# A change to a kernel

A Trainium2 kernel in raw Bass for eight cores. Each change is traced through the code before it is run; then its result is given, and at the end why.

## The inputs

From the reference program:

~~~python
D_MODEL = 1024
BATCH = 8
SEQ = 2048
DEPTH = 2
N_META = 16
BLOCK = 128
META_PAD = BLOCK - N_META
HEAD_DIM = 64
ROPE_THETA = 10000.0
NORM_EPS = 1e-6
NEG_INF = -1e30
SWA_HEADS = D_MODEL // (2 * HEAD_DIM)
SWA_KV_HEADS = SWA_HEADS // 4
SWA_GROUP = SWA_HEADS // SWA_KV_HEADS
SWA_WINDOW = 128
SWA_WIDTH = SWA_HEADS * HEAD_DIM
SWA_KV_WIDTH = SWA_KV_HEADS * HEAD_DIM
CONV_CHANNELS = D_MODEL // 2
CONV_WIDTH = 31
CONV_LN_EPS = 1e-5
SB_HEADS = D_MODEL // HEAD_DIM
SB_WIDTH = SB_HEADS * HEAD_DIM
AB_SPLITS = (SWA_WIDTH, SWA_KV_WIDTH, SWA_KV_WIDTH, SWA_WIDTH, 2 * CONV_CHANNELS, CONV_CHANNELS)
AB_IN = sum(AB_SPLITS)
AB_MIX = SWA_WIDTH + CONV_CHANNELS
SB_SPLITS = (SB_WIDTH, SB_WIDTH, SB_WIDTH, SB_WIDTH)
SB_IN = sum(SB_SPLITS)
N_EVEN = (DEPTH + 1) // 2
N_ODD = DEPTH // 2
def setup_inputs(seed: int = 0) -> dict:
    key = jax.random.key(seed)
    ks = jax.random.split(key, 16)
    f32 = jnp.float32
    nrm = lambda k, s: jax.random.normal(k, s, dtype=f32)
    return {
        "x": nrm(ks[0], (BATCH, SEQ, D_MODEL)),
        "meta_tokens": nrm(ks[1], (N_META, D_MODEL)),
        "ab_pre_norm": 1.0 + 0.05 * nrm(ks[2], (N_EVEN, D_MODEL)),
        "ab_w_in": nrm(ks[3], (N_EVEN, D_MODEL, AB_IN)) * D_MODEL ** -0.5,
        "ab_sinks": nrm(ks[4], (N_EVEN, SWA_HEADS)),
        "ab_conv_w": nrm(ks[5], (N_EVEN, CONV_WIDTH, CONV_CHANNELS)) * CONV_WIDTH ** -0.5,
        "ab_conv_b": 0.02 * nrm(ks[6], (N_EVEN, CONV_CHANNELS)),
        "ab_conv_ln_g": 1.0 + 0.05 * nrm(ks[7], (N_EVEN, CONV_CHANNELS)),
        "ab_conv_ln_b": 0.02 * nrm(ks[8], (N_EVEN, CONV_CHANNELS)),
        "ab_w_pw2": nrm(ks[9], (N_EVEN, CONV_CHANNELS, CONV_CHANNELS)) * CONV_CHANNELS ** -0.5,
        "ab_w_out": nrm(ks[10], (N_EVEN, AB_MIX, D_MODEL)) * AB_MIX ** -0.5,
        "ab_post_norm": 1.0 + 0.05 * nrm(ks[11], (N_EVEN, D_MODEL)),
        "sb_pre_norm": 1.0 + 0.05 * nrm(ks[12], (N_ODD, D_MODEL)),
        "sb_w_in": nrm(ks[13], (N_ODD, D_MODEL, SB_IN)) * D_MODEL ** -0.5,
        "sb_w_out": nrm(ks[14], (N_ODD, SB_WIDTH, D_MODEL)) * SB_WIDTH ** -0.5,
        "sb_post_norm": 1.0 + 0.05 * nrm(ks[15], (N_ODD, D_MODEL)),
    }
~~~

## The kernel

This version passes the check below. Parts that the changes do not touch are left out, as marked.

~~~python
import numpy as np
from contextlib import ExitStack
import concourse.bass as bass
import concourse.mybir as mybir
from concourse.bass_utils import run_bass_kernel_spmd
F32 = mybir.dt.float32
BF16 = mybir.dt.bfloat16
AF = mybir.ActivationFunctionType
ALU = mybir.AluOpType
D = 1024
T = 2176
NB = 17
PAD = 112
SEQ = 2048
NEG = -240000.0
NEG_SB = -30000.0
NOC = 22
W0C = NOC * 128
EPS = 1e-6
C_K, C_V, C_Q, C_GLU, C_GA, C_GB = 0, 1, 2, 6, 14, 18
W0_PARTS = [(0, 2), (2, 6), (6, 10), (10, 14), (14, 18), (18, 22)]
K_ID, K_TRI, K_COMP, K_ONES, K_ONE, K_ID32 = 0, 128, 256, 384, 512, 576
K_SBM = 608
NCB = K_SBM + 512
D_L0M = NCB
NCD = NCB + 256
V_GPRE0, V_GPRE1, V_CW, V_CB, V_LNG, V_LNB = 0, 8, 16, 16 + 128, 16 + 132, 16 + 136
V_META1, V_META0, V_SINK = 156, 157, 158
NVEC = 162
R_GPOST0, R_GPOST1 = 0, 1024
NROW = 2048
class Engine:
    def __init__(self, e):
        self.e = e
        self.seen = {}
    def wait_ge(self, sem, value):
        if value > self.seen.get(sem.name, 0):
            self.seen[sem.name] = value
            self.e.wait_ge(sem, value)
class Arena:
    def __init__(self, ap, nwords):
        self.ap = ap
        self.n = nwords
        self.off = 0
    def f32(self, n):
        assert self.off + n <= self.n, ('SBUF arena overflow', self.off, n, self.n)
        a = self.ap[:, self.off:self.off + n]
        self.off += n
        return a
    def bf16(self, n):
        w = (n + 1) // 2
        return self.f32(w).bitcast(BF16)
    def mark(self):
        return self.off
    def reset(self, m):
        self.off = m
CH = [(0, 4), (4, 4), (8, 4), (12, 3), (15, 2)]
NCH = len(CH)
NT = [1, 2] + [3] * 15
SC = [sum(NT[:n]) for n in range(NB + 1)]
CHUNK_OF = [c for c, (_, nb) in enumerate(CH) for _ in range(nb)]
LAST_MAIN = NCH - 2
def lo_of(c):
    return PAD if c == 0 else 0
def slot_conv(c):
    return 3 * CH[c][1]
def slot_ln(c):
    return 3 * CH[c][1] + 4
def slot_pw(c):
    return 3 * CH[c][1] + 8
def slot_out(c):
    return 3 * CH[c][1] + 12
STEPS = [(j, m) for j in range(8) for m in range(j + 1, -1, -1)]
NS = len(STEPS)
CARRY = [sum(1 for _, m in STEPS[:i] if m > 0) for i in range(NS + 1)]
GROUPS = ([('g', n) for n in range(3)] + [('q', n) for n in range(3)] + [('k', n) for n in range(3)] + [('v', m) for m in range(7)]
          + [('v', 7), ('g', 3), ('q', 3), ('k', 3), ('k', 4), ('v', 8)])
NG = len(GROUPS)
NEARLY = 16
UNITS = [(k, hf) for k, (kind, n) in enumerate(GROUPS) for hf in ((0, 1) if kind in 'gq' or (kind == 'k' and n < 4) else (2,))]
UNIT0 = 2
GATES_EV = 18
def col0(i):
    j, m = STEPS[i]
    return 128 if m == j + 1 else 0
def carried(g):
    return CARRY[NS] * (g // NS) + CARRY[g % NS]
def blocks_of(k):
    kind, n = GROUPS[k]
    return {'g': 4 * n + 5, 'q': 4 * n + 5, 'k': min(4 * n + 4, NB), 'v': min(2 * n + 2, NB)}[kind]
def nslots(it):
    if it < 0:
        return 30
    return slot_out(it) + 2 * CH[it][1] if it < NCH else 11
# ... lines 95 to 122 left out
MAIN = {it: main_items(it) for it in range(-1, NCH + 1)}
def ahead(it, s, d):
    return [i for kind, i in (MAIN[it][s + d] if s + d < len(MAIN[it]) else []) if kind == 'T']
def in_slot(it, s, kind, i):
    return 0 <= s < len(MAIN[it]) and (kind, i) in MAIN[it][s]
def out_blocks(it, s):
    found = []
    for c, t in ((it - 1, s + nslots(it - 1)), (it, s)):
        if 0 <= c < NCH:
            for k in range(CH[c][1]):
                off = t - slot_out(c) - 2 * k
                if 0 <= off <= 9:
                    found.append((c, k, off))
    return found
OUT_BANKS = [(6, 7), (2, 3), (4, 5), (6, 7)]
ITS = [(it, s) for it in range(-1, NCH + 1) for s in range(nslots(it))]
MAIN_BANK = {}
for _it, _s in ITS:
    for _k, _off in [(k, off) for c, k, off in out_blocks(_it, _s) if off == 6]:
        MAIN_BANK[_it, _s, 'T1', _k] = len(MAIN_BANK) % 2
    for _kind, _i in MAIN[_it][_s]:
        MAIN_BANK[_it, _s, _kind, _i] = len(MAIN_BANK) % 2
def build():
    nc = bass.Bass('TRN2', target_bir_lowering=False, dynamic_dma_scratch_size=4096)
    dt = lambda name, shape, kind='ExternalInput': nc.dram_tensor(name, shape, F32, kind=kind).ap()
# ... lines 148 to 160 left out
    x1d = nc.dram_tensor('x1d', [3, 128, 8, 512], BF16, kind='Internal').ap()
    w0_r = w0_d.rearrange('(k p) n -> p k n', p=128)
    rope3 = rope_d.rearrange('p (k n) -> p k n', k=2)
    with ExitStack() as st:
        NW = 56220
        arena_t = st.enter_context(nc.sbuf_tensor('arena', [128, NW], F32))
        ps = st.enter_context(nc.psum_tensor('ps', [128, 4096], F32))
        A = Arena(arena_t, NW)
        def sem(name):
            return st.enter_context(nc.semaphore(name))
        def bank(i):
            return ps[:, i * 512:(i + 1) * 512]
        def bankbf(i):
            return ps[:, i * 512:(i + 1) * 512].bitcast(BF16)
        cst = A.bf16(NCB)
        vecs = A.f32(NVEC)
        rows = A.f32(D)
# ... lines 178 to 180 left out
        ors = A.f32(33)
# ... lines 182 to 234 left out
        mixT1 = A.bf16(8 * SEQ).rearrange('p (k n) -> p k n', k=8)
        qT1s.append(A.bf16(SEQ))
        kT1s.append(A.bf16(9 * 256).rearrange('p (m r k) -> p m r k', m=9, r=2))
        v1s.append(A.bf16(9 * 256).rearrange('p (m r d) -> p m r d', m=9, r=2))
        gT1 = A.bf16(SEQ)
        e_sb = [A.f32(1024).rearrange('p (s r q) -> p s r q', s=2, r=2) for _ in range(4)]
        sx = [A.f32(512).rearrange('p (s q) -> p s q', s=2) for _ in range(2)]
        sp = [A.bf16(512).rearrange('p (s q) -> p s q', s=2) for _ in range(2)]
        a_sb = [A.bf16(1024).rearrange('p (s r q) -> p s r q', s=2, r=2) for _ in range(3)]
        wout1 = A.bf16(8 * D).rearrange('p (k n) -> p k n', k=8)
        hr1 = [A.f32(D) for _ in range(4)]
        ptmp1 = [A.f32(512) for _ in range(2)]
        junk1 = A.bf16(D)
        d_cst, d_mask, d_vecs, d_rows, d_cs = sem('d_cst'), sem('d_mask'), sem('d_vecs'), sem('d_rows'), sem('d_cs')
        d_w0 = [sem('d_w0_%d' % i) for i in range(len(W0_PARTS))]
        d_wpw2, d_wout0, d_wout1, d_out = sem('d_wpw2'), sem('d_wout0'), sem('d_wout1'), sem('d_out')
        d_w1 = [sem('d_w1_%d' % i) for i in range(2)]
        d_xin = [sem('d_xin%d' % i) for i in range(2)]
        d_hl = [sem('d_hl%d' % i) for i in range(3)]
        d_hs = [sem('d_hs%d' % i) for i in range(3)]
        d_us = sem('d_us')
        d_x1s = [sem('d_x1s%d' % i) for i in range(2)]
        d_x1l = [sem('d_x1l%d' % i) for i in range(3)]
        d_hr = [sem('d_hr%d' % i) for i in range(4)]
# ... lines 259 to 266 left out
                                                           sem('s_ln'), sem('s_r'), sem('s_mixa'))
        s_cv, s_y, s_st, s_mean, s_msq, s_var, s_lnv, s_rstd, s_zc, s_z = (
            sem('s_cv'), sem('s_y'), sem('s_st'), sem('s_mean'), sem('s_msq'), sem('s_var'), sem('s_lnv'), sem('s_rstd'),
            sem('s_zc'), sem('s_z'))
        s_cact, s_pw, s_mixc = sem('s_cact'), sem('s_pw'), sem('s_mixc')
        s_op, s_osq, s_oss, s_ome, s_ors, s_oe, s_hadd = (sem('s_op'), sem('s_osq'), sem('s_oss'), sem('s_ome'), sem('s_ors'),
                                                          sem('s_oe'), sem('s_hadd'))
        s_sq1, s_me1, s_rs1, s_xs1, s_xT1, s_xn1 = (sem('s_sq1'), sem('s_me1'), sem('s_rs1'), sem('s_xs1'), sem('s_xT1'),
                                                    sem('s_xn1'))
        s_pj, s_ev, s_gate = sem('s_pj'), sem('s_ev'), sem('s_gate')
        s_pad = sem('s_pad')
        s_z1, s_e, s_t, s_s, s_sp, s_P, s_cy, s_X, s_a, s_o, s_mix = (
            sem('s_z1'), sem('s_e'), sem('s_t'), sem('s_s'), sem('s_sp'), sem('s_P'), sem('s_cy'), sem('s_X'), sem('s_a'),
            sem('s_o'), sem('s_mix'))
        def dims(c):
            b0, nb = CH[c]
            return b0, nb, lo_of(c), nb * 128
        def sync_program(e):
            sp_ = Engine(e)
            def load_x(b):
                if b == 0:
                    sp_.wait_ge(s_zx, 1)
                    e.dma_start(out=xin[0][PAD:128, :], in_=meta_d).then_inc(d_xin[0], 16)
                elif b < NB:
                    sp_.wait_ge(s_xs, b - 1)
                    e.dma_start(out=xin[b % 2], in_=x_d[(b - 1) * 128:b * 128, :]).then_inc(d_xin[b % 2], 16)
            def load_residual(b):
                if b == 0:
                    sp_.wait_ge(s_zh, 1)
                    e.dma_start(out=hres[0][PAD:128, :], in_=meta_d).then_inc(d_hl[0], 16)
                else:
                    sp_.wait_ge(s_xs1, b - 2)
                    sp_.wait_ge(d_hs[b % 3], 16 * (b // 3))
                    e.dma_start(out=hres[b % 3], in_=x_d[(b - 1) * 128:b * 128, :]).then_inc(d_hl[b % 3], 16)
            def load_tables(c):
                b0, nb, lo, nt = dims(c)
                sp_.wait_ge(s_rope, 5 * c)
                e.dma_start(out=cs[:, :, 0:nt], in_=rope3[:, :, b0 * 128:b0 * 128 + nt]).then_inc(d_cs, 16)
            def shift_copies(c):
                b0, nb, lo, nt = dims(c)
                sp_.wait_ge(s_u, 4 * c + 4)
                sp_.wait_ge(s_halo, c + 1)
                sp_.wait_ge(s_cv, 4 * c)
                for s in range(4):
                    for q in range(4):
                        e.dma_start(out=ustack[32 * s:32 * s + 32, q:16:4, 0:nt - lo + 28],
                                    in_=ubuf[32 * q:32 * q + 32, :, s:s + nt - lo + 28]).then_inc(d_us, 16)
# ... lines 314 to 316 left out
            load_tables(0)
            e.dma_start(out=rows, in_=rows_d[:, R_GPOST0:R_GPOST0 + D]).then_inc(d_rows, 16)
            for it, s in ITS:
                for b in ahead(it, s, 0):
# ... lines 321 to 325 left out
                for c, k, off in out_blocks(it, s):
# ... lines 327 to 329 left out
                    if off == 3:
                        sp_.wait_ge(s_hadd, 2 * b + 2)
                        e.dma_start(out=hd[b * 128:(b + 1) * 128, :], in_=hres[b % 3]).then_inc(d_hs[b % 3], 16)
                    if off == 7 and b < 12:
                        sp_.wait_ge(s_xn1, b + 1)
                        e.dma_start(out=x1d[b // 4][:, :, b % 4 * 128:b % 4 * 128 + 128],
                                    in_=x1s[b % 2].rearrange('p (k n) -> p k n', k=8)).then_inc(d_x1s[b % 2], 16)
                if (it, s) == (NCH - 1, 0):
                    sp_.wait_ge(s_pgb, 4 * NCH)
                    sp_.wait_ge(d_x1s[0], 16 * 6)
                    sp_.wait_ge(d_x1s[1], 16 * 6)
                    for t in range(3):
                        e.dma_start(out=xnT1[:, :, 512 * t:512 * t + 512], in_=x1d[t]).then_inc(d_x1l[t], 16)
            sp_.wait_ge(s_oe, 2 * NB)
            e.dma_start(out=rows, in_=rows_d[:, R_GPOST1:R_GPOST1 + D]).then_inc(d_rows, 16)
            sp_.wait_ge(s_xn1, NB)
            for i in range(3):
                sp_.wait_ge(d_hs[i], 16 * len(range(i, NB, 3)))
            for b in range(1, NB + 4):
                if b >= 5:
                    sp_.wait_ge(s_hadd, 2 * NB + 2 * (b - 4))
                    e.dma_start(out=out_d[(b - 5) * 128:(b - 4) * 128, :], in_=hr1[b % 4]).then_inc(d_out, 16)
                if b < NB:
                    if b >= 5:
                        sp_.wait_ge(d_out, 16 * (b - 4))
                    e.dma_start(out=hr1[b % 4], in_=hd[b * 128:(b + 1) * 128, :]).then_inc(d_hr[b % 4], 16)
            sp_.wait_ge(d_out, 16 * (NB - 1))
        def pool_program(e):
            po = Engine(e)
            e.dma_start(out=cst, in_=cst_d[:, 0:NCB]).then_inc(d_cst, 16)
# ... lines 360 to 367 left out
            e.dma_start(out=wout0, in_=wout0_d.rearrange('(k p) n -> p k n', p=128)).then_inc(d_wout0, 16)
            po.wait_ge(s_mh, 1)
            def inverse_rms(b):
                po.wait_ge(s_sq, b + 1)
                e.tensor_scalar(out=rs0[:, b:b + 1], in0=ss0[:, b:b + 1], scalar1=EPS, scalar2=None, op0=ALU.add).then_inc(s_me, 1)
                po.wait_ge(s_me, b + 1)
                e.tensor_tensor(out=rs0[:, b:b + 1], in0=rs0[:, b:b + 1], in1=mhalf, op=ALU.pow).then_inc(s_rs, 1)
            def inverse_rms_out(n):
                po.wait_ge(s_osq, 2 * n + 2)
                e.tensor_tensor(out=osum[:, n:n + 1], in0=ostat[:, 2 * n:2 * n + 1], in1=ostat[:, 2 * n + 1:2 * n + 2],
                                op=ALU.add).then_inc(s_oss, 1)
                po.wait_ge(s_oss, n + 1)
                e.tensor_scalar(out=osum[:, n:n + 1], in0=osum[:, n:n + 1], scalar1=EPS, scalar2=None, op0=ALU.add).then_inc(s_ome, 1)
                po.wait_ge(s_ome, n + 1)
                e.tensor_tensor(out=ors[:, n:n + 1], in0=osum[:, n:n + 1], in1=mhalf, op=ALU.pow).then_inc(s_ors, 1)
            def mix_attention(n):
                c = CHUNK_OF[n]
                b0, nb, lo, nt = dims(c)
                q0 = lo if n == 0 else 0
                w = 128 - q0
                bi = n - b0
                po.wait_ge(s_og, n + 1)
                po.wait_ge(s_r, n + 1)
                po.wait_ge(s_op, 2 * b0)
                e.tensor_tensor(out=mixT[:, 0:4, bi * 128 + q0:bi * 128 + 128],
                                in0=og[:, 0:4 * w].rearrange('p (i q) -> p i q', i=4),
                                in1=den[:, 0:4 * w].rearrange('p (i q) -> p i q', i=4), op=ALU.mult).then_inc(s_mixa, 1)
            inverse_rms(0)
            inverse_rms(1)
            for it, s in ITS:
# ... lines 398 to 407 left out
                for c, k, off in out_blocks(it, s):
# ... lines 409 to 417 left out
                    if off == 4:
                        po.wait_ge(s_sq1, b + 1)
                        e.tensor_scalar(out=rs1[:, b:b + 1], in0=ss1[:, b:b + 1], scalar1=EPS, scalar2=None,
                                        op0=ALU.add).then_inc(s_me1, 1)
                        po.wait_ge(s_me1, b + 1)
                        e.tensor_tensor(out=rs1[:, b:b + 1], in0=rs1[:, b:b + 1], in1=mhalf, op=ALU.pow).then_inc(s_rs1, 1)
                for kind, i in MAIN[it][s]:
                    c = it + 1
                    if kind in 'kq':
                        b0, nb, lo, nt = dims(c)
                        r = 5 * c + (0 if kind == 'k' else i + 1)
                        po.wait_ge(s_rope, r + 1)
                        if kind == 'k':
                            dst = kT[:, b0 * 128 + lo:b0 * 128 + nt]
                        else:
                            po.wait_ge(s_sc, SC[CH[c - 2][0] + CH[c - 2][1]] if c >= 2 else 0)
                            dst = qTs[c % 2][:, i, lo:nt]
                        e.tensor_tensor(out=dst, in0=ropeA[:, 0:nt - lo], in1=ropeB[:, 0:nt - lo], op=ALU.add).then_inc(s_radd, 1)
                for b in ahead(it, s, 2):
                    inverse_rms(b)
                if (it, s) == (NCH - 1, 0):
                    po.wait_ge(s_pgb, 4 * NCH)
                    po.wait_ge(s_xs, NB)
                    for c in range(2):
                        e.dma_start(out=w1b[c], in_=w1_d[c].rearrange('(k p) n -> p k n', p=128)).then_inc(d_w1[c % 2], 16)
                    e.memset(kT1s[0][:, 8, :, 64:128], 0.0).then_inc(s_pad, 1)
                    e.memset(v1s[0][:, 8, :, :], 0.0).then_inc(s_pad, 1)
            po.wait_ge(s_xn1, NB)
            po.wait_ge(s_hadd, 2 * NB)
            e.memset(kT1s[1][:, 8, :, 64:128], 0.0).then_inc(s_pad, 1)
            e.memset(v1s[1][:, 8, :, :], 0.0).then_inc(s_pad, 1)
            for i in range(3):
                po.wait_ge(d_hs[i], 16 * len(range(i, NB, 3)))
            e.dma_start(out=wout1, in_=wout1_d.rearrange('(k p) n -> p k n', p=128)).then_inc(d_wout1, 16)
            def pair_sum(g):
                c0 = col0(g % NS)
                po.wait_ge(s_t, g + 1)
                po.wait_ge(s_sp, g - 1)
                e.tensor_tensor(out=sx[g % 2][:, :, c0:256], in0=e_sb[g % 4][:, :, 0, c0:256], in1=e_sb[g % 4][:, :, 1, c0:256],
                                op=ALU.add).then_inc(s_s, 1)
            for g in range(8 * NS):
                pair_sum(g)
                if g % NS == UNIT0 + len(UNITS) and g // NS < 6:
                    c = g // NS + 2
                    po.wait_ge(s_pj, NG * c)
                    e.dma_start(out=w1b[c % 2], in_=w1_d[c].rearrange('(k p) n -> p k n', p=128)).then_inc(d_w1[c % 2], 16)
            for b in range(1, NB):
                inverse_rms_out(NB + b - 1)
                for half in range(2):
                    po.wait_ge(d_hr[b % 4], 16 * ((b - 1) // 4 + 1))
                    po.wait_ge(s_oe, 2 * (NB + b - 1) + half + 1)
                    hs = hr1[b % 4][:, half * 512:(half + 1) * 512]
                    e.tensor_tensor(out=hs, in0=hs, in1=ptmp1[half], op=ALU.add).then_inc(s_hadd, 1)
        def pe_program(e):
            pe = Engine(e)
            freed = []
            def rotate():
                if len(freed) >= 2:
                    s, v = freed[-2]
                    pe.wait_ge(s, v)
                return len(freed) % 2
            def transposes(src, bk):
                for kc in range(8):
                    m_ = e.transpose(out=bankbf(bk)[:, kc * 128:(kc + 1) * 128], in_=src[:, kc * 128:(kc + 1) * 128], identity=ident)
                return m_
            def proj(c, bk, oc):
                b0, nb, lo, nt = dims(c)
                pe.wait_ge(s_xn, b0 + nb)
                for i, (a, z) in enumerate(W0_PARTS):
                    if a <= oc < z:
                        pe.wait_ge(d_w0[i], 16)
                for kc in range(8):
                    m_ = e.matmul(out=bank(bk)[:, 0:nt - lo], lhsT=w0[:, kc, oc * 128:(oc + 1) * 128],
                                  rhs=xnTs[c % 2][:, kc, lo:nt], start=kc == 0, stop=kc == 7)
                return m_
# ... lines 493 to 583 left out
            def statistics(c, i):
                lo, nt = dims(c)[2:]
                pe.wait_ge(s_y, 8 * c + 2 * i + 2)
                if i == 0:
                    n = CH[c][0] + CH[c][1]
                    pe.wait_ge(s_den, n)
                    pe.wait_ge(s_og, n)
                e.matmul(out=bank(6)[:, 0:nt - lo], lhsT=ones512, rhs=ybf[i % 2][:, 0:nt - lo], start=i == 0, stop=i == 3)
                e.matmul(out=bank(7)[:, 0:nt - lo], lhsT=ones512, rhs=ysq[i % 2][:, 0:nt - lo], start=i == 0,
                         stop=i == 3).then_inc(s_st, 1)
            def convolution(c, i):
                b0, nb, lo, nt = dims(c)
                pe.wait_ge(d_us, 256 * (c + 1))
                pe.wait_ge(s_cw, 16)
                pe.wait_ge(s_p, SC[b0 + nb])
                for t in range(8):
                    for q in range(4):
                        m_ = e.matmul(out=bank(2 + i)[32 * q:32 * q + 32, 0:nt - lo], lhsT=cw[:, 4 * i + q, t, :],
                                      rhs=ustack[:, 4 * i + q, 4 * t:4 * t + nt - lo], start=t == 0, stop=t == 7,
                                      skip_group_check=True)
                m_.then_inc(s_cv, 1)
            def second_pointwise(c, oc):
                lo, nt = dims(c)[2:]
                pe.wait_ge(d_wpw2, 16)
                pe.wait_ge(s_zc, 4 * c + 4)
                for kc in range(4):
                    pe.wait_ge(s_cact, 4 * c + kc + 1)
                    m_ = e.matmul(out=bank(2 + oc)[:, 0:nt - lo], lhsT=wpw2[:, kc, oc * 128:(oc + 1) * 128], rhs=cact[:, kc, 0:nt - lo],
                                  start=kc == 0, stop=kc == 3)
                m_.then_inc(s_pw, 1)
# ... lines 614 to 628 left out
            def project(c, k, hf, bk):
                kind, n = GROUPS[k]
                pe.wait_ge(d_w1[c % 2], 16 * (c // 2 + 1))
                if c == 0:
                    for t in range(3):
                        pe.wait_ge(d_x1l[t], 16 if blocks_of(k) > 4 * t else 0)
                    pe.wait_ge(s_xn1, blocks_of(k) if blocks_of(k) > 12 else 0)
                if kind == 'v':
                    nk = 128 if n < 8 else 64
                    for r in range(2):
                        for kc in range(8):
                            m_ = e.matmul(out=bank(bk)[0:nk, r * 128:(r + 1) * 128],
                                          lhsT=xnT1[:, kc, 256 * n + r:256 * n + 2 * nk:2], rhs=w1b[c % 2][:, kc, 256:384],
                                          start=kc == 0, stop=kc == 7)
                    m_.then_inc(s_pj, 1)
                    return
                col, b0, nb = {'q': (0, 1 + 4 * n, 4), 'k': (128, 4 * n, 4 if n < 4 else 1), 'g': (384, 1 + 4 * n, 4)}[kind]
                for kc in [range(0, 4), range(4, 8), range(8)][hf]:
                    m_ = e.matmul(out=bank(bk)[:, 0:128 * nb], lhsT=w1b[c % 2][:, kc, col:col + 128], rhs=xnT1[:, kc, b0 * 128:(b0 + nb) * 128],
                                  start=kc == 0, stop=kc == 7)
                if hf != 0:
                    m_.then_inc(s_pj, 1)
# ... lines 651 to 673 left out
            def scores(g):
# ... lines 675 to 677 left out
                pe.wait_ge(s_ev, NG * (c + 1))
                pe.wait_ge(s_e, g - 1)
                for r in range(2):
                    for s in range(2):
# ... lines 682 to 693 left out
            def sums(g):
                i = g % NS
                j, m = STEPS[i]
                c0 = col0(i)
                pe.wait_ge(s_sp, g + 1)
                if m == j + 1:
                    pe.wait_ge(s_X, g)
                e.matmul(out=Pb[:, :, c0:256], lhsT=tri, rhs=sp[g % 2][:, :, c0:256], start=m == j + 1, stop=m == 0,
                         skip_group_check=True).then_inc(s_P, 1)
            def carry(g):
                i = g % NS
                c0 = col0(i)
                if STEPS[i][1] > 0:
                    pe.wait_ge(s_X, g + 1)
                    e.matmul(out=Pb[:, :, c0:256], lhsT=comp, rhs=sp[g % 2][:, :, c0:256], start=False, stop=False,
                             skip_group_check=True).then_inc(s_cy, 1)
            def weighted(g):
                c, i = g // NS, g % NS
                j, m = STEPS[i]
                c0 = col0(i)
                pe.wait_ge(s_a, g + 1)
                if m == j + 1:
                    pe.wait_ge(s_mix, 8 * c + j)
                for r in range(2):
                    for s in range(2):
                        m_ = e.matmul(out=bank(6)[s * 64:(s + 1) * 64, c0:256], lhsT=v1s[c % 2][:, m, r, s * 64:(s + 1) * 64],
                                      rhs=a_sb[g % 3][:, s, r, c0:256], start=m == j + 1 and r == 0, stop=m == 0 and r == 1,
                                      skip_group_check=True)
                m_.then_inc(s_o, 1)
            pe.wait_ge(s_pad, 4)
            pe.wait_ge(s_oe, 2 * NB)
            for g in range(3):
                scores(g)
            for g in range(8 * NS):
                c, i = g // NS, g % NS
                sums(g)
                if g + 3 < 8 * NS:
                    scores(g + 3)
                if c < 7 and 0 <= i - UNIT0 < len(UNITS):
                    k, hf = UNITS[i - UNIT0]
                    if hf != 1:
                        pe.wait_ge(s_ev, NG * (c + 1) + k)
                    project(c + 1, k, hf, 7)
                if g >= 1:
                    weighted(g - 1)
                carry(g)
            weighted(8 * NS - 1)
            pe.wait_ge(d_wout1, 16)
            for b in range(1, NB):
                for half in range(2):
                    u = 2 * (b - 1) + half
                    pe.wait_ge(s_mix, 64)
                    if u >= 4:
                        pe.wait_ge(s_oe, 2 * NB + u - 3)
                    for c in range(8):
                        m = e.matmul(out=bank(u % 4), lhsT=mixT1[:, c, (b - 1) * 128:b * 128],
                                     rhs=wout1[:, c, half * 512:(half + 1) * 512], start=c == 0, stop=c == 7)
                    m.then_inc(s_op, 1)
        def act_program(e):
            ac = Engine(e)
            squared = [(s_sq, 0)]
            def square(b):
                ac.wait_ge(*squared[-1])
                squared.append((s_sq, b + 1))
                ac.wait_ge(d_xin[b % 2], 16 * (b // 2 + 1))
                e.activation(out=junk, in_=xin[b % 2], func=AF.Square, scale=1.0 / 32.0, accum_out=ss0[:, b:b + 1]).then_inc(s_sq, 1)
            def out_square(n, half, bk, junk_):
                ac.wait_ge(s_op, 2 * n + half + 1)
                ac.wait_ge(*squared[-1])
                squared.append((s_osq, 2 * n + half + 1))
                e.activation(out=junk_[:, half * 512:(half + 1) * 512], in_=bank(bk), func=AF.Square, scale=1.0 / 32.0,
                             accum_out=ostat[:, 2 * n + half:2 * n + half + 1]).then_inc(s_osq, 1)
            def probabilities(n, ti):
                w = 16 if n == 0 else 128
                b0_bank = 4 if n >= 2 and ti == 1 else 2
                bias = vecs[:, V_META0:V_META0 + 1] if ti == NT[n] - 1 else 0.0
                ac.wait_ge(s_sc, SC[n] + ti + 1)
                ac.wait_ge(s_av, n)
                e.activation(out=pT[ti][:, :, 0:4 * w],
                             in_=ps[:, 512 * b0_bank:512 * b0_bank + 1024].rearrange('p (g q) -> p g q', g=2)[:, :, 0:4 * w],
                             func=AF.Exp, scale=0.125, bias=bias).then_inc(s_p, 1)
            def reciprocal(n):
                w = 16 if n == 0 else 128
                ac.wait_ge(s_den, n + 1)
                e.activation(out=den[:, 0:4 * w], in_=den[:, 0:4 * w], func=AF.Ln).then_inc(s_ln, 1)
                ac.wait_ge(s_ln, n + 1)
                e.activation(out=den[:, 0:4 * w], in_=den[:, 0:4 * w], func=AF.Exp, scale=-1.0).then_inc(s_r, 1)
            def conv_out(c, i):
                lo, nt = dims(c)[2:]
                ac.wait_ge(s_cv, 4 * c + i + 1)
                ac.wait_ge(s_st, 4 * c + i - 1)
                bias = vecs[:, V_CB + i:V_CB + i + 1]
                e.activation(out=ybf[i % 2][:, 0:nt - lo], in_=bank(2 + i)[:, 0:nt - lo], func=AF.Identity, bias=bias).then_inc(s_y, 1)
                e.activation(out=ysq[i % 2][:, 0:nt - lo], in_=bank(2 + i)[:, 0:nt - lo], func=AF.Square, bias=bias).then_inc(s_y, 1)
            def norm_of_conv(c):
                n = dims(c)[3] - dims(c)[2]
                ac.wait_ge(s_st, 4 * c + 4)
                ac.wait_ge(s_z, 4 * c)
                e.activation(out=var_sb[:, 0:n], in_=bank(6)[:, 0:n], func=AF.Square).then_inc(s_msq, 1)
                e.activation(out=mean_sb[:, 0:n], in_=bank(6)[:, 0:n], func=AF.Copy).then_inc(s_mean, 1)
                ac.wait_ge(s_var, c + 1)
                e.activation(out=var_sb[:, 0:n], in_=var_sb[:, 0:n], func=AF.Ln, bias=1e-5).then_inc(s_lnv, 1)
                ac.wait_ge(s_lnv, c + 1)
                e.activation(out=var_sb[:, 0:n], in_=var_sb[:, 0:n], func=AF.Exp, scale=-0.5).then_inc(s_rstd, 1)
            def conv_act(c, i):
                n = dims(c)[3] - dims(c)[2]
                ac.wait_ge(s_z, 4 * c + i + 1)
                ac.wait_ge(s_pw, 4 * c)
                e.activation(out=cact[:, i, 0:n], in_=zn[i % 2][:, 0:n], func=AF.Silu, scale=vecs[:, V_LNG + i:V_LNG + i + 1],
                             bias=vecs[:, V_LNB + i:V_LNB + i + 1]).then_inc(s_cact, 1)
# ... lines 804 to 830 left out
            for it, s in ITS:
# ... lines 832 to 855 left out
                for c, k, off in out_blocks(it, s):
# ... lines 857 to 859 left out
                    if off == 4:
                        ac.wait_ge(s_hadd, 2 * b + 2)
                        ac.wait_ge(*squared[-1])
                        squared.append((s_sq1, b + 1))
# ... lines 864 to 869 left out
            def gates(c):
                ac.wait_ge(s_ev, NG * c + GATES_EV)
                ac.wait_ge(s_mix, 8 * c)
                e.activation(out=gT1, in_=graw, func=AF.Silu).then_inc(s_gate, 1)
            def expo(g):
                i = g % NS
                c0 = col0(i)
                ac.wait_ge(s_z1, g + 1)
                ac.wait_ge(s_a, g - 3)
                zs = ps[:, 1024 * (g % 2):1024 * (g % 2) + 1024].rearrange('p (s r q) -> p s r q', s=2, r=2)
                bias = vecs[:, V_META1:V_META1 + 1] if STEPS[i][1] == 0 else 0.0
                e.activation(out=e_sb[g % 4][:, :, :, c0:256], in_=zs[:, :, :, c0:256], func=AF.Exp, bias=bias).then_inc(s_e, 1)
            def logs(g):
                c0 = col0(g % NS)
                ac.wait_ge(s_s, g + 1)
                ac.wait_ge(s_P, g - 1)
                ac.wait_ge(s_cy, carried(g - 1) if g >= 1 else 0)
                e.activation(out=sp[g % 2][:, :, c0:256], in_=sx[g % 2][:, :, c0:256], func=AF.Ln, bias=1.0).then_inc(s_sp, 1)
            def expo_sums(g):
                c0 = col0(g % NS)
                ac.wait_ge(s_P, g + 1)
                ac.wait_ge(s_a, g)
                e.activation(out=bank(5).rearrange('p (s q) -> p s q', s=2)[:, :, c0:256],
                             in_=bank(4).rearrange('p (s q) -> p s q', s=2)[:, :, c0:256], func=AF.Exp, scale=-1.0).then_inc(s_X, 1)
            gates(0)
            expo(0)
            expo(1)
            for g in range(8 * NS):
                logs(g)
                if g + 2 < 8 * NS:
                    expo(g + 2)
                expo_sums(g)
                if g % NS == 0 and g > 0:
                    gates(g // NS)
            for b in range(1, NB):
                for half in range(2):
                    out_square(NB + b - 1, half, (2 * (b - 1) + half) % 4, junk1)
        def dve_program(e):
            dv = Engine(e)
            def scale_block(b):
                dv.wait_ge(s_rs, b + 1)
                dv.wait_ge(s_xT, b - 1)
                e.tensor_scalar(out=xs[b % 2], in0=xin[b % 2], scalar1=rs0[:, b:b + 1], scalar2=None, op0=ALU.mult).then_inc(s_xs, 1)
            def scale_out(n, banks, ptmp_):
                dv.wait_ge(s_ors, n + 1)
                dv.wait_ge(d_rows, 16 if n < NB else 32)
                for half in range(2):
                    dv.wait_ge(s_hadd, 2 * n - 1 + half)
                    e.scalar_tensor_tensor(out=ptmp_[half], in0=bank(banks[half]), scalar=ors[:, n:n + 1],
                                           in1=rows[:, half * 512:(half + 1) * 512], op0=ALU.mult, op1=ALU.mult).then_inc(s_oe, 1)
            def attended(n):
                c = CHUNK_OF[n]
                q0 = PAD if n == 0 else 0
                w = 128 - q0
                bi = n - CH[c][0]
# ... lines 925 to 929 left out
                e.tensor_tensor(out=den[:, 0:4 * w].rearrange('p (i q) -> p i q', i=4),
                                in0=bank(7)[:, 0:4 * w].rearrange('p (i q) -> p i q', i=4),
                                in1=esink.unsqueeze(2).to_broadcast([128, 4, w]), op=ALU.add).then_inc(s_den, 1)
                e.tensor_tensor(out=og[:, 0:4 * w].rearrange('p (i q) -> p i q', i=4),
                                in0=bank(6)[:, 0:4 * w].rearrange('p (i q) -> p i q', i=4),
                                in1=gaT[:, :, bi * 128 + q0:bi * 128 + 128], op=ALU.mult).then_inc(s_og, 1)
            def centre(c, i):
                n = dims(c)[3] - dims(c)[2]
                dv.wait_ge(s_mean, c + 1)
                dv.wait_ge(s_cact, 4 * c + i - 1)
                dv.wait_ge(s_radd, 5 * min(c + 2, NCH))
                e.scalar_tensor_tensor(out=zn[i % 2][:, 0:n], in0=bank(2 + i)[:, 0:n], scalar=vecs[:, V_CB + i:V_CB + i + 1],
                                       in1=mean_sb[:, 0:n], op0=ALU.add, op1=ALU.subtract).then_inc(s_zc, 1)
            def scale_conv(c, i):
                n = dims(c)[3] - dims(c)[2]
                dv.wait_ge(s_rstd, c + 1)
                dv.wait_ge(s_zc, 4 * c + i + 1)
                e.tensor_tensor(out=zn[i % 2][:, 0:n], in0=zn[i % 2][:, 0:n], in1=var_sb[:, 0:n], op=ALU.mult).then_inc(s_z, 1)
            def rotary(c, r, bk):
                n = dims(c)[3] - dims(c)[2]
                lo = lo_of(c)
                dv.wait_ge(d_cs, 16 * (c + 1))
                dv.wait_ge(s_radd, 5 * c + r)
                dv.wait_ge(s_cact, 4 * (c - 1) if c >= 2 else 0)
                e.tensor_tensor(out=ropeA[:, 0:n], in0=bank(bk)[:, 0:n], in1=cs[:, 0, lo:lo + n], op=ALU.mult)
                for q in range(4):
                    src = 32 * (q ^ 1)
                    m_ = e.tensor_tensor(out=ropeB[32 * q:32 * q + 32, 0:n], in0=bank(bk)[src:src + 32, 0:n],
                                         in1=cs[src:src + 32, 1, lo:lo + n], op=ALU.mult)
                m_.then_inc(s_rope, 1)
            def gained(dst, bk, gcol):
                return e.tensor_tensor(out=dst, in0=bankbf(bk).rearrange('p (k n) -> p k n', k=8),
                                       in1=vecs[:, gcol:gcol + 8].unsqueeze(2).to_broadcast([128, 8, 128]), op=ALU.mult)
            def evict(c, k, bk):
                kind, n = GROUPS[k]
                st_ = c % 2
                dv.wait_ge(s_pj, NG * c + k + 1)
                dv.wait_ge(s_o, NS * (c - 1))
                if kind == 'g':
                    dv.wait_ge(s_gate, c)
                    m_ = e.tensor_copy(out=graw[:, 512 * n:512 * n + 512], in_=bank(bk))
                elif kind == 'q':
                    m_ = e.tensor_scalar(out=qT1s[st_][:, 512 * n:512 * n + 512], in0=bank(bk), scalar1=0.125, scalar2=None, op0=ALU.mult)
                elif kind == 'k' and n < 4:
                    m_ = e.tensor_copy(out=kT1s[st_][:, 2 * n:2 * n + 2, :, :], in_=bank(bk).rearrange('p (m k r) -> p m r k', m=2, r=2))
                elif kind == 'k':
                    m_ = e.tensor_copy(out=kT1s[st_][:, 8, :, 0:64], in_=bank(bk)[:, 0:128].rearrange('p (k r) -> p r k', r=2))
                else:
                    nk = 128 if n < 8 else 64
                    dv.wait_ge(s_pad, 2 + 2 * st_ if n == 8 else 0)
                    m_ = e.tensor_copy(out=v1s[st_][0:nk, n, :, :], in_=bank(bk)[0:nk, 0:256].rearrange('p (r d) -> p r d', r=2))
                m_.then_inc(s_ev, 1)
# ... lines 982 to 1014 left out
            for it, s in ITS:
                if 0 <= it < NCH:
# ... lines 1017 to 1034 left out
                    elif slot_pw(it) <= s < slot_out(it):
# ... lines 1036 to 1039 left out
                        e.tensor_tensor(out=mixT[:, 4 + oc, lo:nt], in0=bank(2 + oc)[:, 0:nt - lo], in1=gbT[:, oc, lo:nt],
                                        op=ALU.mult).then_inc(s_mixc, 1)
                for c, k, off in reversed(out_blocks(it, s)):
                    b = CH[c][0] + k
                    if off == 2:
                        scale_out(b, OUT_BANKS[k], ptmp)
                    if off == 5:
                        dv.wait_ge(s_rs1, b + 1)
                        dv.wait_ge(s_xT1, b - 1)
                        e.tensor_scalar(out=xs1[b % 2], in0=hres[b % 3], scalar1=rs1[:, b:b + 1], scalar2=None,
                                        op0=ALU.mult).then_inc(s_xs1, 1)
                    if off == 6:
                        dv.wait_ge(s_xT1, b + 1)
# ... lines 1053 to 1063 left out
            dv.wait_ge(s_xn1, NB)
            dv.wait_ge(s_hadd, 2 * NB)
            def product(g):
                c0 = col0(g % NS)
                dv.wait_ge(s_e, g + 1)
                eb = e_sb[g % 4]
                e.scalar_tensor_tensor(out=eb[:, :, 1, c0:256], in0=eb[:, :, 0, c0:256], scalar=1.0, in1=eb[:, :, 1, c0:256],
                                       op0=ALU.add, op1=ALU.mult).then_inc(s_t, 1)
            def weights(g):
                c0 = col0(g % NS)
                dv.wait_ge(s_t, g + 1)
                dv.wait_ge(s_X, g + 1)
                dv.wait_ge(s_o, g - 2)
                X = bank(5).rearrange('p (s q) -> p s q', s=2)[:, :, c0:256]
                e.tensor_tensor(out=a_sb[g % 3][:, :, :, c0:256], in0=e_sb[g % 4][:, :, :, c0:256],
                                in1=X.unsqueeze(2).to_broadcast([128, 2, 2, 256 - c0]), op=ALU.mult).then_inc(s_a, 1)
            def gated(c, j):
                dv.wait_ge(s_o, NS * c + STEPS.index((j, 0)) + 1)
                dv.wait_ge(s_gate, c + 1)
                e.tensor_tensor(out=mixT1[:, c, 256 * j:256 * j + 256], in0=bank(6)[:, 0:256], in1=gT1[:, 256 * j:256 * j + 256],
                                op=ALU.mult).then_inc(s_mix, 1)
            product(0)
            product(1)
            for g in range(8 * NS):
                c, i = g // NS, g % NS
                if g + 2 < 8 * NS:
                    product(g + 2)
                if g >= 1 and STEPS[(g - 1) % NS][1] == 0:
                    gated((g - 1) // NS, STEPS[(g - 1) % NS][0])
                weights(g)
                if c < 7 and 0 <= i - UNIT0 < len(UNITS) and UNITS[i - UNIT0][1] != 0:
                    evict(c + 1, UNITS[i - UNIT0][0], 7)
            gated(7, 7)
            for b in range(1, NB):
                u = 2 * (b - 1)
                scale_out(NB + b - 1, (u % 4, u % 4 + 1), ptmp1)
        with nc.Block() as block:
            block.tensor(pe_program)
            block.scalar(act_program)
            block.vector(dve_program)
            block.gpsimd(pool_program)
            block.sync(sync_program)
    return nc
def _consts():
    c = np.zeros((128, NCD), np.float32)
# ... lines 1109 to 1122 left out
def _rope_tables():
    p = np.arange(128)
    d = p % 64
    i = d % 32
    inv = (10000.0 ** (-(i.astype(np.float32)) / np.float32(32.0))).astype(np.float32)
    pos = np.maximum(np.arange(T) - PAD, 0).astype(np.float32)
    ang = (pos[None, :] * inv[:, None]).astype(np.float32)
    cos = np.cos(ang).astype(np.float32)
    sin = np.sin(ang).astype(np.float32)
    sgn = np.where(d < 32, 1.0, -1.0).astype(np.float32)[:, None]
    return np.ascontiguousarray(np.concatenate([cos, sin * sgn], axis=1).astype(np.float32))
def _pair_heads(w):
    wh = w.reshape(w.shape[0], 8, 64)
    return np.concatenate([wh[:, [i, 4 + i], :].reshape(w.shape[0], 128) for i in range(4)], axis=1)
def _layout_w0(w_in):
    q, k, v, ga, glu, gb = np.split(w_in, [512, 640, 768, 1280, 2304], axis=1)
    a, b = glu[:, :512], glu[:, 512:]
    turn = np.concatenate([x[:, i * 128:(i + 1) * 128] for i in range(4) for x in (b, a)], axis=1)
    return np.ascontiguousarray(np.concatenate([k, v, _pair_heads(q), turn, _pair_heads(ga), gb], axis=1).astype(np.float32))
def _layout_wout0(w):
    return np.ascontiguousarray(np.concatenate([_pair_heads(w[:512].T).T, w[512:]], axis=0).astype(np.float32))
def _layout_w1(w_in):
    q, k, v, g = np.split(w_in, 4, axis=1)
    out = np.empty((8, D, 512), np.float32)
    for c in range(8):
        sl = slice(c * 128, (c + 1) * 128)
        out[c] = np.concatenate([q[:, sl], k[:, sl], v[:, sl], g[:, sl]], axis=1)
    return out
def _fm(vec, nchunk):
    return np.ascontiguousarray(np.asarray(vec, np.float32).reshape(nchunk, 128).T)
def _conv_taps(w):
    w32 = np.zeros((32, 512), np.float32)
    w32[:31] = w
    return w32.reshape(8, 4, 16, 32).transpose(1, 3, 2, 0).reshape(128, 128)
_NC_CACHE = {}
# ... lines 1158 to 1172 left out
    rows = np.zeros((128, NROW), np.float32)
# ... lines 1174 to 1187 left out
~~~

## The check

Each version is built for the chip and then run in the instruction-level simulator with its race detector on. The run must end, and the outputs must be finite and agree with the reference within bounds. A version can fail by a data race, a semaphore race, a deadlock, NaN or inf, wrong values, a read of memory that it has not written, or a refusal by the build. The simulator fills memory that was never written with NaN and refuses most reads of bytes that still belong to an earlier tile.

## Change 1, to the kernel above

~~~diff
--- before.py
+++ after.py
@@ -134,6 +134,11 @@
                 if 0 <= off <= 9:
                     found.append((c, k, off))
     return found
+OUT_STEP = []
+for _u in range(32):
+    OUT_STEP.append(max(STEPS.index((_u // 4, 0)) + 2, OUT_STEP[-1] + 1 if OUT_STEP else 0))
+def out_bank(u):
+    return 7 if OUT_STEP[u] < NS else u % 4
 OUT_BANKS = [(6, 7), (2, 3), (4, 5), (6, 7)]
 ITS = [(it, s) for it in range(-1, NCH + 1) for s in range(nslots(it))]
 MAIN_BANK = {}
@@ -243,7 +248,7 @@
         a_sb = [A.bf16(1024).rearrange('p (s r q) -> p s r q', s=2, r=2) for _ in range(3)]
         wout1 = A.bf16(8 * D).rearrange('p (k n) -> p k n', k=8)
         hr1 = [A.f32(D) for _ in range(4)]
-        ptmp1 = [A.f32(512) for _ in range(2)]
+        yg = [A.f32(512) for _ in range(4)]
         junk1 = A.bf16(D)
         d_cst, d_mask, d_vecs, d_rows, d_cs = sem('d_cst'), sem('d_mask'), sem('d_vecs'), sem('d_rows'), sem('d_cs')
         d_w0 = [sem('d_w0_%d' % i) for i in range(len(W0_PARTS))]
@@ -273,6 +278,7 @@
                                                           sem('s_oe'), sem('s_hadd'))
         s_sq1, s_me1, s_rs1, s_xs1, s_xT1, s_xn1 = (sem('s_sq1'), sem('s_me1'), sem('s_rs1'), sem('s_xs1'), sem('s_xT1'),
                                                     sem('s_xn1'))
+        s_yg, s_yr = sem('s_yg'), sem('s_yr')
         s_pj, s_ev, s_gate = sem('s_pj'), sem('s_ev'), sem('s_gate')
         s_pad = sem('s_pad')
         s_z1, s_e, s_t, s_s, s_sp, s_P, s_cy, s_X, s_a, s_o, s_mix = (
@@ -347,7 +353,7 @@
                 sp_.wait_ge(d_hs[i], 16 * len(range(i, NB, 3)))
             for b in range(1, NB + 4):
                 if b >= 5:
-                    sp_.wait_ge(s_hadd, 2 * NB + 2 * (b - 4))
+                    sp_.wait_ge(s_yr, 2 * (b - 4))
                     e.dma_start(out=out_d[(b - 5) * 128:(b - 4) * 128, :], in_=hr1[b % 4]).then_inc(d_out, 16)
                 if b < NB:
                     if b >= 5:
@@ -461,13 +467,11 @@
                     c = g // NS + 2
                     po.wait_ge(s_pj, NG * c)
                     e.dma_start(out=w1b[c % 2], in_=w1_d[c].rearrange('(k p) n -> p k n', p=128)).then_inc(d_w1[c % 2], 16)
+                if g // NS == 7 and g % NS - 1 in OUT_STEP and OUT_STEP.index(g % NS - 1) % 2 == 1:
+                    inverse_rms_out(NB + OUT_STEP.index(g % NS - 1) // 2)
             for b in range(1, NB):
-                inverse_rms_out(NB + b - 1)
-                for half in range(2):
-                    po.wait_ge(d_hr[b % 4], 16 * ((b - 1) // 4 + 1))
-                    po.wait_ge(s_oe, 2 * (NB + b - 1) + half + 1)
-                    hs = hr1[b % 4][:, half * 512:(half + 1) * 512]
-                    e.tensor_tensor(out=hs, in0=hs, in1=ptmp1[half], op=ALU.add).then_inc(s_hadd, 1)
+                if OUT_STEP[2 * b - 1] >= NS - 1:
+                    inverse_rms_out(NB + b - 1)
         def pe_program(e):
             pe = Engine(e)
             freed = []
@@ -720,6 +724,20 @@
                                       rhs=a_sb[g % 3][:, s, r, c0:256], start=m == j + 1 and r == 0, stop=m == 0 and r == 1,
                                       skip_group_check=True)
                 m_.then_inc(s_o, 1)
+            def output1(u):
+                b, half = u // 2 + 1, u % 2
+                pe.wait_ge(d_wout1, 16)
+                pe.wait_ge(s_mix, 56 + u // 4 + 1)
+                if out_bank(u) == 7:
+                    pe.wait_ge(s_ev, NG * 8)
+                    pe.wait_ge(s_yg, u)
+                    pe.wait_ge(s_osq, 2 * NB + u)
+                else:
+                    pe.wait_ge(s_e, 8 * NS)
+                for c in range(8):
+                    m_ = e.matmul(out=bank(out_bank(u)), lhsT=mixT1[:, c, (b - 1) * 128:b * 128],
+                                  rhs=wout1[:, c, half * 512:(half + 1) * 512], start=c == 0, stop=c == 7)
+                m_.then_inc(s_op, 1)
             pe.wait_ge(s_pad, 4)
             pe.wait_ge(s_oe, 2 * NB)
             for g in range(3):
@@ -734,21 +752,15 @@
                     if hf != 1:
                         pe.wait_ge(s_ev, NG * (c + 1) + k)
                     project(c + 1, k, hf, 7)
+                if c == 7 and i in OUT_STEP:
+                    output1(OUT_STEP.index(i))
                 if g >= 1:
                     weighted(g - 1)
                 carry(g)
             weighted(8 * NS - 1)
-            pe.wait_ge(d_wout1, 16)
-            for b in range(1, NB):
-                for half in range(2):
-                    u = 2 * (b - 1) + half
-                    pe.wait_ge(s_mix, 64)
-                    if u >= 4:
-                        pe.wait_ge(s_oe, 2 * NB + u - 3)
-                    for c in range(8):
-                        m = e.matmul(out=bank(u % 4), lhsT=mixT1[:, c, (b - 1) * 128:b * 128],
-                                     rhs=wout1[:, c, half * 512:(half + 1) * 512], start=c == 0, stop=c == 7)
-                    m.then_inc(s_op, 1)
+            for u in range(32):
+                if OUT_STEP[u] >= NS:
+                    output1(u)
         def act_program(e):
             ac = Engine(e)
             squared = [(s_sq, 0)]
@@ -901,9 +913,12 @@
                 expo_sums(g)
                 if g % NS == 0 and g > 0:
                     gates(g // NS)
-            for b in range(1, NB):
-                for half in range(2):
-                    out_square(NB + b - 1, half, (2 * (b - 1) + half) % 4, junk1)
+                if g // NS == 7 and g % NS in OUT_STEP:
+                    u = OUT_STEP.index(g % NS)
+                    out_square(NB + u // 2, u % 2, 7, junk1)
+            for u in range(32):
+                if OUT_STEP[u] >= NS:
+                    out_square(NB + u // 2, u % 2, out_bank(u), junk1)
         def dve_program(e):
             dv = Engine(e)
             def scale_block(b):
@@ -912,7 +927,7 @@
                 e.tensor_scalar(out=xs[b % 2], in0=xin[b % 2], scalar1=rs0[:, b:b + 1], scalar2=None, op0=ALU.mult).then_inc(s_xs, 1)
             def scale_out(n, banks, ptmp_):
                 dv.wait_ge(s_ors, n + 1)
-                dv.wait_ge(d_rows, 16 if n < NB else 32)
+                dv.wait_ge(d_rows, 16)
                 for half in range(2):
                     dv.wait_ge(s_hadd, 2 * n - 1 + half)
                     e.scalar_tensor_tensor(out=ptmp_[half], in0=bank(banks[half]), scalar=ors[:, n:n + 1],
@@ -1082,6 +1097,22 @@
                 dv.wait_ge(s_gate, c + 1)
                 e.tensor_tensor(out=mixT1[:, c, 256 * j:256 * j + 256], in0=bank(6)[:, 0:256], in1=gT1[:, 256 * j:256 * j + 256],
                                 op=ALU.mult).then_inc(s_mix, 1)
+            def gained_output(u):
+                half = u % 2
+                dv.wait_ge(d_rows, 32)
+                dv.wait_ge(s_op, 2 * NB + u + 1)
+                dv.wait_ge(s_yr, u - 3)
+                e.tensor_tensor(out=yg[u % 4], in0=bank(out_bank(u)), in1=rows[:, half * 512:(half + 1) * 512],
+                                op=ALU.mult).then_inc(s_yg, 1)
+            def finished_output(b):
+                dv.wait_ge(s_ors, NB + b)
+                dv.wait_ge(d_hr[b % 4], 16 * ((b - 1) // 4 + 1))
+                for half in range(2):
+                    u = 2 * (b - 1) + half
+                    dv.wait_ge(s_yg, u + 1)
+                    hs = hr1[b % 4][:, half * 512:(half + 1) * 512]
+                    e.scalar_tensor_tensor(out=hs, in0=yg[u % 4], scalar=ors[:, NB + b - 1:NB + b], in1=hs, op0=ALU.mult,
+                                           op1=ALU.add).then_inc(s_yr, 1)
             product(0)
             product(1)
             for g in range(8 * NS):
@@ -1093,10 +1124,16 @@
                 weights(g)
                 if c < 7 and 0 <= i - UNIT0 < len(UNITS) and UNITS[i - UNIT0][1] != 0:
                     evict(c + 1, UNITS[i - UNIT0][0], 7)
+                if c == 7 and i in OUT_STEP:
+                    gained_output(OUT_STEP.index(i))
+                if c == 7 and i - 2 in OUT_STEP and OUT_STEP.index(i - 2) % 2 == 1:
+                    finished_output(OUT_STEP.index(i - 2) // 2 + 1)
             gated(7, 7)
-            for b in range(1, NB):
-                u = 2 * (b - 1)
-                scale_out(NB + b - 1, (u % 4, u % 4 + 1), ptmp1)
+            for u in range(32):
+                if OUT_STEP[u] >= NS:
+                    gained_output(u)
+                    if u % 2 == 1:
+                        finished_output(u // 2 + 1)
         with nc.Block() as block:
             block.tensor(pe_program)
             block.scalar(act_program)
~~~

### Trace

1. The diff, in order.
 - `OUT_STEP`, `out_bank`: schedule 32 output units and pick a PSUM bank for each.
 - `yg` replaces `ptmp1`: four [128,512] F32 buffers for two; `junk1` moves.
 - New semaphores `s_yg`, `s_yr`.
 - Sync: the output store waits on `s_yr`, not `s_hadd`.
 - Pool: the closing additions go; `inverse_rms_out` moves into the loop and a short tail.
 - PE: `output1` in bank 7 during pair 7, tail units in banks 0-3; old loop removed.
 - ACT: `out_square` moves likewise.
 - DVE: `scale_out` is layer 0 only; `gained_output` and `finished_output` are added, in the loop and the tail.

2. The schedule. `STEPS` has 2+3+...+9 = 44 entries, so NS = 44. Index of (j,0): 1, 4, 8, 13, 19, 26, 34, 43. `OUT_STEP` is 3-6, 7-10, 11-14, 15-18, 21-24, 28-31, 36-39, 45-48. Units 0-27 use bank 7; units 28-31 are in the tail with banks 0-3. No step repeats, so each `.index` call is unambiguous.

3. Is mixT1 ready? Unit u waits `s_mix` at `56 + u // 4 + 1`. Unit 0 at step 3 needs 57, given by `gated(7,0)` on DVE at step 2, which needs `weighted` of step 1, issued by PE at step 2. Unit 4 at step 7 needs 58, given at step 5. Unit 28 needs 64, from `gated(7, 7)` after the loop. The columns read, `(b-1)*128`, lie in the 256-column group j = u//4. These reads follow their writes.

4. Can PE overwrite bank 7 too early? `s_ev` at `NG * 8` = 176 covers every projection eviction. `s_yg >= u` covers DVE's read of unit u-1, and `s_osq >= 2 * NB + u` covers ACT's square of it (34 from layer 0 plus u). Attention uses banks 0-3 for scores, 4 for sums, 5 for exponentials, 6 for weighted values. Tail units wait `s_e` at 352, the last `expo`. PE's writes are ordered behind both readers.

5. Could the loop deadlock? At step 4 PE needs `gained_output(0)` from DVE step 3 and the square from ACT step 3. ACT issues `out_square` after `expo_sums(g)`, so `carry(g)` has what it needs. DVE's `gated` at step 5 needs `weighted(4)`, issued by PE after `output1(2)` at step 5; that unit asks for `s_yg` 2 and `s_osq` 36, both from step 4. Pool at step 5 runs `inverse_rms_out(17)`, needing `s_osq` 36, from ACT step 4. DVE at step 6 runs `finished_output(1)`, needing `s_ors` 18. Each wait points to an earlier or already reachable instruction, so no cycle appears.

6. Is yg recycled safely? `gained_output(u)` waits `s_yr >= u - 3`, so u-4 has been consumed. Unit 4 at step 7 needs 1, produced at step 6; unit 6 at step 9 needs 3, produced at step 8. Unit 28 needs 25, produced at step 39. `finished_output` waits `s_yg` before reading. The four slots hold.

7. Residuals and output. Sync loads blocks 1-4 without needing a store; at b=5 it waits `s_yr` 2, stores block 1, waits `d_out` 16, then reloads slot 1. `finished_output` waits `d_hr[b % 4]` and updates `hr1` in place, halves matched with u. `rows` is reloaded after `s_oe` 34 and read after `d_rows` 32. These counts agree.

8. Pool's tail. Loop trips cover odd units 1 to 27, the last at step 40. Tail condition `OUT_STEP[2 * b - 1] >= NS - 1` picks b = 15 and 16 (46, 48). That gives `s_ors` 17 + 16 = 33, and `ors` has 33 columns.

9. Operands and space. `gained_output` takes one PSUM input and one SBUF input; `finished_output` takes SBUF inputs with a per-partition scalar, all starting at partition 0. Growth is 1024 words, 4096 bytes per partition; `NW` is unchanged. The arena total cannot be formed because its middle allocations are left out, so nothing rests on it.

10. Who reads the output bank, and in what order? ACT's `out_square` waits:
 `ac.wait_ge(s_op, 2 * n + half + 1)`
 plus the preceding square. DVE's new read waits:
 `dv.wait_ge(s_op, 2 * NB + u + 1)` and `dv.wait_ge(s_yr, u - 3)`.
 For u=0 both ask for `s_op` 35, both read all of bank 7 on all 128 partitions. Does any other wait separate them? `s_yr` concerns unit u-4; `squared[-1]` concerns ACT's earlier squares. DVE's preceding `weights(3)` waits `s_X`, raised by `expo_sums(3)`, which precedes `out_square(0)` on ACT, so it does not order the square itself. Neither engine waits for the other's read of unit u.

11. Did the removed code order them? Formerly DVE read the bank in `scale_out` behind `s_ors`, which Pool raised only after `s_osq` covered both halves. Square first, then DVE read. The change moves DVE's bank read before the reciprocal root, so that chain now guards only `finished_output`, which reads SBUF.

12. Does a read beside a read matter? The Trainium skill's PSUM page states that two engines on one bank and quadrant at once raise PSUM_COLLISION, reads against reads included, with wrong data for the readers. Addresses coincide here across all four quadrants.

13. Can the overlap actually occur? In the tail, unit 28 has both engines waiting for `s_op` 63; if each has drained its loop, the same increment releases both on bank 0. In the loop, unit 0 can be released likewise once `weights(3)` ends before the eight matmuls. Among printed passing lines, `centre` follows `conv_out` through `s_mean`, and `weights` and `expo_sums` alternate through `s_X` and `s_a`, so those pairs are ordered.

14. Weighing. Counts, slot reuse, residual traffic and progress all close. The one open place is the unordered ACT and DVE read of the output bank, first at unit 0 in bank 7 and again in banks 0-3. Both values are only read, so a detector that requires a write would let this through; that is the main doubt. By the hardware rule it is a bank conflict, so the forecast is a race report of the PSUM kind.

Verdict before the run: it fails with a data race (chance of passing: 42 in 100).

### Result

The version failed with a data race.

~~~text
PsumBankConflict: PSUM bank conflict (core 0): Activation READ(ps) and the earlier DVE READ(ps) both use PSUM bank 7, partitions 0-31, and nothing orders them: the earlier instruction is DVE instruction #1224 and engine Activation is only synchronized with DVE instructions through #1221.
Prior Instruction I-17222 : DVE TensorTensor out=[dt.float32@arena_set+48287:[[56220, 128], [1, 512]]] in=[dt.float32@ps_set+3584:[[4096, 128], [1, 512]], dt.float32@arena_set+722:[[56220, 128], [1, 512]]] op=AluOpType.mult  update:S[s_yg]++1
Current Instruction I-13884 : ACT Activation out=[dt.bfloat16@arena_set+100670:[[112440, 128], [1, 512]], dt.float32@arena_set+1848:[[56220, 128], [1, 1]]] in=[dt.float32@ps_set+3584:[[4096, 128], [1, 512]], 0, 0.03125, 0] func=ActivationFunctionType.Square  update:S[s_osq]++1
~~~

## Trying a fix

Step 10 found this fault: the Activation read is `out_square` raising `s_osq`, and DVE #1224 is `gained_output` raising `s_yg`, both on bank 7. One wait on `s_osq` restores square first, then DVE read, and covers banks 0-3 too.

~~~diff
--- before.py
+++ after.py
@@ -1102,4 +1102,5 @@
                 dv.wait_ge(d_rows, 32)
                 dv.wait_ge(s_op, 2 * NB + u + 1)
+                dv.wait_ge(s_osq, 2 * NB + u + 1)
                 dv.wait_ge(s_yr, u - 3)
                 e.tensor_tensor(out=yg[u % 4], in0=bank(out_bank(u)), in1=rows[:, half * 512:(half + 1) * 512],
~~~

Unit u's square raises `s_osq` to 35 + u, exactly what `gained_output` now awaits, in loop and tail. ACT reaches that square after `expo_sums(g)`, needing `weights(g-1)` and PE's `output1`, neither of which needs this DVE read, so no cycle appears. Later squares wait for earlier ones, so the count is ordered. No space is added. The remaining risk is a fault hidden behind the first, such as the moved `junk1` or left-out waits; passing looks likely. Chance of passing: 88 in 100.

The patched version passed the check.

The run confirms that the wait on `s_osq` removes the report and that no second fault or deadlock shows; the patched version was not run on a chip. The patch cures the fault: DVE's read of each unit now follows ACT's square, in bank 7 and in banks 0-3. It gives up only the overlap of those two reads, and the adjoining `s_op` wait is now implied, since the square itself waits for that count.

## Why change 1 failed

The Trainium skill's PSUM page gives the rule that decides the case: two engines on one bank and quadrant at once collide, two reads included, and for ScalarE and VectorE it measures PSUM_COLLISION and wrong data (not run on a chip for this kernel). Before the change `scale_out` read the bank only behind `s_ors`, which Pool raised after `po.wait_ge(s_osq, 2 * n + 2)`.

The trace in hindsight. The forecast was right. Step 10 decided it, and step 11 named the lost protection. Steps 2, 3, 6 and 8 also hold: the schedule 3-6 to 45-48, the thresholds 57, 58 and 64, the `yg` slots and the 33 `s_ors` counts recount. The result settles the doubt in step 14, "a detector that requires a write would let this through": the checker reports read against read. The tail collision of step 13 was not reached in the failing run, and the same wait orders it in the patched version. Step 9 left the arena total open because allocations are left out; the patched version builds with the same buffers.

To carry over. When a change moves a PSUM read ahead of a wait, list every access by another engine to the same bank and quadrant, and check that some semaphore still orders it against the moved read. Reads belong on the list too, since on trn2 two engines reading one bank and quadrant together also collide.
